# A change to a kernel

A Trainium2 kernel in Tile. Each change is traced through the code before it is run; then its result is given, and at the end why.

## The inputs

From the reference program:

~~~python
D_MODEL = 1024
BATCH = 1
SEQ = 256
DEPTH = 2
GRID_W = 64
CTX_LEN = 256
N_EVEN = (DEPTH + 1) // 2
N_ODD = DEPTH // 2
MIX_WIDTH = D_MODEL
DA_HEADS = 4
DA_DK = 64
DA_DV = 2 * DA_DK
MLA_HEADS = 4
MLA_NOPE = 128
MLA_ROPE = 64
MLA_V = 128
MLA_Q_LORA = 256
MLA_KV_LORA = 128
EV_IN = 3 * DA_HEADS * 2 * DA_DK + MLA_Q_LORA + MLA_KV_LORA + MLA_ROPE
NA_HEADS = 16
NA_DH = 64
NA_KH = 8
NA_KW = 16
D_FF = -(-8 * D_MODEL // (3 * 256)) * 256
ROPE_THETA = 10000.0
Q_BLOCK = 128
EPS = 1e-6
NEG_INF = -1e30
CHUNK = 64
PE_DIM = 256
M_HEADS = 4
M_DK = 256
M_DV = 256
M_QK = M_HEADS * M_DK
M_V = M_HEADS * M_DV
CONV_K = 4
R_HEADS = 4
R_DK = 256
R_DV = 512
R_QK = R_HEADS * R_DK
R_V = R_HEADS * R_DV
ROPE_BASE = 10000.0
D_FF_2 = 4 * D_MODEL
IN_SIZES = (M_QK, M_QK, M_V, M_V, M_HEADS, M_HEADS, R_QK, R_QK, R_V, R_V, D_MODEL, D_MODEL)
N_IN = M_QK * 2 + M_V * 2 + M_HEADS * 2 + R_QK * 2 + R_V * 2 + D_MODEL * 2
F_GATE_OFFSET = M_QK * 2 + M_V * 2 + M_HEADS
def setup_inputs(seed=0):
    out = dict(first_inputs(seed))
    for name, value in second_inputs(seed + 1).items():
        if name != "x":
            out[name + "_2"] = value
    return out
def setup_inputs(seed=0):
    import zlib
    import numpy as np
    out = dict(_drawn_inputs(seed))
    spreads = {}
    factors = {'da_q_g': 5.784,
     'da_k_g': 5.042,
     'da_lq1': 200.0,
     'da_lk1': 3.212,
     'da_lq2': 3.305,
     'mla_q_a_g': 8.0,
     'mla_kv_a_g': 5.48,
     'mla_q_g': 8.0,
     'mla_k_g': 8.0,
     'mla_kr_g': 8.0,
     'na_q_g': 8.0,
     'na_k_g': 8.0,
     'na_rpb': 5.832,
     'conv_b_2': 8.0,
     'm_norm_g_2': 3.234,
     'r_norm_g_2': 3.182,
     'b_ff2_2': 3.392,
     'norm3_g_2': 21.02,
     'b_ff1_2': 3.148}
    for name, (base, spread) in spreads.items():
        noise = np.random.default_rng([zlib.crc32(name.encode()), seed]).standard_normal(out[name].shape)
        drawn = base * np.exp(spread * noise) if base else spread * noise
        out[name] = __import__('jax').numpy.asarray(drawn.astype(out[name].dtype))
    for name, factor in factors.items():
        out[name] = (out[name] * factor).astype(out[name].dtype)
    return out
~~~

## The kernel

This version passes the check below. Parts that the changes do not touch are left out, as marked.

~~~python
import math
import numpy as np
import concourse.bacc as bacc
import concourse.bass as bass
import concourse.tile as tile
from concourse import mybir
from concourse.bass_utils import run_bass_kernel_spmd
F32 = mybir.dt.float32
FR = mybir.dt.float32r
AF = mybir.ActivationFunctionType
OP = mybir.AluOpType
X = mybir.AxisListType.X
PSUM = bass.MemoryType.PSUM
P = 128
D = 1024
EPS = 1e-6
NEG = -1e30
FT = 22
TOK = (2, 3, 0, 1)
WIN = {}
for _n, _b in (("mq", 2), ("mk", 2), ("mv", 2), ("mo", 2), ("rq", 2), ("rk", 2), ("rv", 4), ("rg", 4), ("gm", 2), ("gr", 2)):
    WIN[_n] = (sum(b for _, b in WIN.values()), _b)
WIN_AT = {"mq": 0, "mk": 1024, "mv": 2048, "mo": 3072, "rq": 4104, "rk": 5128, "rv": 6152, "rg": 8200, "gm": 10248, "gr": 11272}
COLS = (
    ("mod_b0", 48), ("mod_b1", 48), ("mix_g0", 8), ("mix_g1", 8), ("ffn_g0", 8), ("ffn_g1", 8),
    ("q_a_g", 2), ("kv_a_g", 1), ("mq_g", 1), ("mk_g", 1), ("da_o_g", 1), ("na_q_g", 1), ("na_k_g", 1),
    ("n1g0", 8), ("n1g1", 8), ("n2g0", 8), ("n2g1", 8), ("n3g0", 8), ("n3g1", 8),
    ("b_mq0", 8), ("b_mk0", 8), ("b_rq0", 8), ("b_rk0", 8), ("b_mq1", 8), ("b_mk1", 8), ("b_rq1", 8), ("b_rk1", 8),
    ("cw0", 64), ("cw1", 64), ("cb0", 16), ("cb1", 16), ("mng0", 8), ("mng1", 8), ("rng0", 16), ("rng1", 16),
    ("bf0", 32), ("bf1", 32),
)
ROWS = (
    ("da_q", 64), ("da_qs", 64), ("da_k", 64), ("da_ks", 64), ("ml_q", 64), ("ml_qs", 64), ("ml_k", 64), ("ml_ks", 64),
    ("lq1", 64), ("lk1", 64), ("lq2", 64), ("lk2", 64), ("gb0", 8), ("gb1", 8),
)
def offsets(spec):
    at, out = 0, {}
    for n, w in spec:
        out[n] = (at, w)
        at += w
    return out, at
COL_AT, NCOL = offsets(COLS)
ROW_AT, NROW = offsets(ROWS)
class Act:
    def __init__(self, net, kt, ntok):
        self.wide = ntok == 512
        n = (kt + 3) // 4
        self.h = [net.slot([P, 4, 512], FR) for _ in range(n)]
        self.l = [net.slot([P, 4, 512], FR) for _ in range(n)] if self.wide else self.h
        self.ntok = ntok
    def hi(self, k, t):
        return self.h[k // 4][:, k % 4, t * P:(t + 1) * P]
    def lo(self, k, t):
        o = 0 if self.wide else 256
        return self.l[k // 4][:, k % 4, o + t * P:o + (t + 1) * P]
    def hin(self, k, n, t):
        return self.h[k // 4][:, k % 4:k % 4 + n, t * P:(t + 1) * P]
    def lon(self, k, n, t):
        o = 0 if self.wide else 256
        return self.l[k // 4][:, k % 4:k % 4 + n, o + t * P:o + (t + 1) * P]
    def m2(self, k):
        v = self.h[k // 4][:, k % 4:k % 4 + 2, :]
        return v[:, :, 0:256], v[:, :, 256:512]
    def mhi(self, k):
        return self.h[k // 4][:, k % 4, :self.ntok]
    def mlo(self, k):
        o = 0 if self.wide else 256
        return self.l[k // 4][:, k % 4, o:o + self.ntok]
class Net:
    def __init__(self, tc, a, dbg=None):
        self.tc, self.nc, self.a = tc, tc.nc, a
        self.dbg = dbg or (lambda *x: None)
        self.n = 0
        self.turn = 0
        self.pool_share = 3
    def uid(self, s):
        self.n += 1
        return f"{s}{self.n}"
    def slot(self, shape, dt=F32):
        return self.slots.tile(shape, dt, name=self.uid("a"), tag="a")
    def s2(self, shape=(P, 512), dt=F32):
        return self.scr.tile(list(shape), dt, name=self.uid("s"), tag="s")
    def tiny(self, n, dt=F32):
        return self.tin.tile([P, n], dt, name=self.uid("t"), tag="t" if n <= 16 else f"t{n}")
    def mm(self):
        return self.ps.tile([P, 512], F32, name=self.uid("m"), tag="mm", bufs=4)
    def at(self):
        return self.ps.tile([P, 512], F32, name=self.uid("q"), tag="at", bufs=3)
    def ob(self):
        return self.ps.tile([P, 512], F32, name=self.uid("o"), tag="o", bufs=1)
    def col(self, name, k=None):
        o, w = COL_AT[name]
        return self.pcol[:, o:o + w] if k is None else self.pcol[:, o + k:o + k + 1]
    def row(self, name):
        o, w = ROW_AT[name]
        return self.prow[:, o:o + w]
    def chunk(self, src, k0, nk, n):
        nc = self.nc
        raw = self.wp.tile([P, nk, n], F32, name=self.uid("wr"), tag="wr", bufs=4)
        nc.sync.dma_start(raw, src[:, k0:k0 + nk, :])
        hi = self.wp.tile([P, nk, n], FR, name=self.uid("wh"), tag="wh", bufs=5)
        lo = self.wp.tile([P, nk, n], FR, name=self.uid("wl"), tag="wl", bufs=5)
        nc.scalar.copy(hi, raw)
        self.turn += 1
        e = nc.gpsimd if self.turn % self.pool_share == 0 else nc.vector
        e.tensor_tensor(lo, raw, hi.bitcast(F32), op=OP.subtract)
        return hi, lo
    def mm3(self, out, ah, al, bh, bl, first, last):
        nc = self.nc
        nc.tensor.matmul(out, ah, bh, start=first, stop=False)
        nc.tensor.matmul(out, ah, bl, start=False, stop=False)
        nc.tensor.matmul(out, al, bh, start=False, stop=last)
    def gemm(self, src, kt, n, toks, evac, order="k", first=0):
        chunks = [(k, min(2, kt - k)) for k in range(0, kt, 2)]
        chunks = chunks[first // 2:] + chunks[:first // 2]
        outs = [None] * len(toks)
        ws = []
        def run(i, c):
            act, ta, t = toks[i]
            if c == 0:
                outs[i] = self.mm()
            o = outs[i][:, :n]
            (k0, nk), (wh, wl) = chunks[c], ws[c]
            end = c == len(chunks) - 1
            for j in range(nk):
                self.mm3(o, act.hi(k0 + j, ta), act.lo(k0 + j, ta), wh[:, j, :], wl[:, j, :], c == 0 and j == 0, end and j == nk - 1)
            if end:
                evac(t, o)
# ... lines 129 to 154 left out
    def transpose(self, srcs):
        o = self.at()
        for j, s in enumerate(srcs):
            self.nc.tensor.transpose(o[:, j * P:(j + 1) * P], s, self.ident)
        return o
    def split(self, o, n, act, k, t, scale=None, gains=None):
        nc = self.nc
        src = o[:, :n * P].rearrange("p (j t) -> p j t", t=P)
# ... lines 163 to 175 left out
    def rsqrt(self, var, n):
        r = self.tiny(n)
        self.nc.gpsimd.tensor_tensor(r, var, self.mhalf[:, :n], op=OP.pow)
        return r
    def rstd(self, x):
        nc = self.nc
        ss = self.tiny(2)
        for j in range(2):
            junk = self.s2()
            nc.scalar.activation(junk, x[:, j * 512:(j + 1) * 512], AF.Square, scale=1 / 32, accum_out=ss[:, j:j + 1])
        m = self.tiny(1)
        nc.vector.scalar_tensor_tensor(m, ss[:, 0:1], EPS, ss[:, 1:2], op0=OP.add, op1=OP.add)
        return self.rsqrt(m, 1)
    def normed(self, x, act, t, a, b=None):
        nc = self.nc
        r = self.rstd(x)
        for j in range(2):
# ... lines 193 to 199 left out
            for i in range(4):
# ... lines 201 to 204 left out
                else:
                    nc.scalar.activation(y[:, c], o[:, c], AF.Identity, scale=a[:, k:k + 1], bias=b[:, k:k + 1])
            y = y.rearrange("p (j t) -> p j t", t=P)
            h = act.hin(4 * j, 4, t)
            nc.scalar.copy(h, y)
            nc.vector.tensor_tensor(act.lon(4 * j, 4, t), y, h.bitcast(F32), op=OP.subtract)
    def raw(self, o):
        r = self.s2()[:, :o.shape[1]]
        self.nc.scalar.copy(r, o)
        return r
    def head_rms(self, o, g, d):
        nc = self.nc
        sq = self.s2()
        nc.scalar.activation(sq[:, :g * d], o, AF.Square)
        ss = self.tiny(g)
        nc.vector.tensor_reduce(ss, sq[:, :g * d].rearrange("p (g d) -> p g d", d=d), axis=X, op=OP.add)
        m = self.tiny(g)
        nc.vector.tensor_scalar(m, ss, 1.0 / d, EPS, op0=OP.mult, op1=OP.add)
        return self.rsqrt(m, g)
    def scaled(self, o, r, g, d):
        y = self.s2()
        self.nc.vector.tensor_tensor(y[:, :g * d].rearrange("p (g d) -> p g d", d=d), o.rearrange("p (g d) -> p g d", d=d),
                                     r[:, :, None].to_broadcast([P, g, d]), op=OP.mult)
        return y
    def rope(self, q, tab, t, g, gain):
# ... lines 230 to 245 left out
        return y
    def softmax(self, o, n, scale, sums):
        nc = self.nc
        mx = self.tiny(1)
        nc.vector.tensor_reduce(mx, o[:, :n], axis=X, op=OP.max)
        nm = self.tiny(1)
        nc.vector.tensor_scalar(nm, mx, -scale, None, op0=OP.mult)
        e = self.s2()
        nc.scalar.activation(e[:, :n], o[:, :n], AF.Exp, scale=scale, bias=nm, accum_out=sums)
        return e
    def pv(self, out, e, n, vs):
        nc = self.nc
        nk = n // P
        o = self.transpose([e[:, i * P:(i + 1) * P] for i in range(nk)])
        pt = self.s2()
        self.turn2 = getattr(self, "turn2", 0) + 1
        if self.turn2 % 2:
            nc.scalar.copy(pt[:, :n], o[:, :n])
        else:
            nc.vector.tensor_copy(pt[:, :n], o[:, :n])
        for i in range(nk):
            nc.tensor.matmul(out, pt[:, i * P:(i + 1) * P], vs[i], start=(i == 0), stop=(i == nk - 1))
    def gates(self, l, idx, conds):
        nc = self.nc
        gt = self.slot([P, 2, D])
        for c in range(conds):
            for j in range(2):
                o = self.at()
                for i in range(4):
                    k = idx * 8 + 4 * j + i
                    s = self.mod[l][:, c, k:k + 1]
                    nc.tensor.transpose(o[:, i * P:(i + 1) * P], s.to_broadcast([P, P]), self.ident)
                nc.scalar.copy(gt[:, c, j * 512:(j + 1) * 512], o)
        return gt
    def modulation(self, l, k0, k1, conds, pool=(), early=False):
        nc = self.nc
        m, acc = self.mod[l], self.macc
        for k in range(k0, k1):
            if early:
                if k % 2 == 0:
                    w2 = self.slot([P, 2, D])
                    nc.sync.dma_start(w2, self.a["mod_w"][l, k:k + 2].rearrange("k p d -> p k d"))
                w = w2[:, k % 2, :]
            else:
                w = self.wp.tile([P, D], F32, name=self.uid("mw"), tag="mw", bufs=2)
                nc.sync.dma_start(w, self.a["mod_w"][l, k])
            for c in range(conds):
                for j in range(2):
                    s = slice(j * 512, (j + 1) * 512)
                    out = w[:, s] if c == conds - 1 else self.s2()
                    ac = acc[:, l, j, c, k:k + 1]
                    if (k, c) in pool:
                        nc.gpsimd.tensor_tensor(out, w[:, s], self.cb[:, c, s], op=OP.mult)
                        nc.scalar.activation(out, out, AF.Copy, accum_out=ac)
                    else:
                        nc.vector.scalar_tensor_tensor(out, w[:, s], 1.0, self.cb[:, c, s], op0=OP.mult, op1=OP.mult, accum_out=ac)
        o, _ = COL_AT[f"mod_b{l}"]
        for c in range(conds):
            nc.vector.tensor_tensor(m[:, c, k0:k1], acc[:, l, 0, c, k0:k1], acc[:, l, 1, c, k0:k1], op=OP.add)
            nc.vector.tensor_tensor(m[:, c, k0:k1], m[:, c, k0:k1], self.pcol[:, o + k0:o + k1], op=OP.add)
    def affine(self, l, shift, g, c):
        a = self.tiny(8)
        m = self.mod[l]
        self.nc.vector.scalar_tensor_tensor(a, m[:, c, shift * 8 + 8:shift * 8 + 16], 1.0, g, op0=OP.add, op1=OP.mult)
        return a, m[:, c, shift * 8:shift * 8 + 8]
    def add_gated(self, xt, gate):
        def evac(nb):
            def f(t, o):
                x, c = xt(t)
                s = slice(nb * 512, (nb + 1) * 512)
                tmp = self.s2()
                self.nc.vector.tensor_tensor(tmp, o, gate[:, c, s], op=OP.mult)
                self.nc.gpsimd.tensor_tensor(x[:, s], x[:, s], tmp, op=OP.add)
            return f
        return evac
    def run(self):
        tc, nc, a = self.tc, self.nc, self.a
        with tc.tile_pool(name="k", bufs=1) as self.kp, tc.tile_pool(name="w", bufs=1) as self.wp, \
                tc.tile_pool(name="a", bufs=12) as self.slots, tc.tile_pool(name="s", bufs=12) as self.scr, \
                tc.tile_pool(name="t", bufs=24) as self.tin, \
                tc.tile_pool(name="ps", bufs=1, space=PSUM) as self.ps:
            self.constants()
            self.first()
            self.second()
    def const(self, name, shape):
        t = self.kp.tile(shape, F32, name=name, tag=name)
        self.nc.sync.dma_start(t, self.a[name])
        return t
    def constants(self):
        nc = self.nc
        self.cb = self.slot([P, 2, D])
        nc.sync.dma_start(self.cb[:, 0, :], self.a["c"].to_broadcast([P, D]))
        nc.sync.dma_start(self.cb[:, 1, :], self.a["c_ctx"].to_broadcast([P, D]))
        nc.scalar.activation(self.cb, self.cb, AF.Silu)
        self.mhalf = self.kp.tile([P, 16], F32, name="mhalf")
        nc.vector.memset(self.mhalf, -0.5)
        self.macc = self.kp.tile([P, 2, 2, 2, 48], F32, name="macc")
        self.mod = [self.kp.tile([P, 2, 48], F32, name=f"mod{l}") for l in range(2)]
        self.pcol = self.const("pcol", [P, NCOL])
        self.modulation(0, 0, 16, 2, {(k, 1) for k in range(16) if k % 3}, early=True)
        self.load_x()
        self.prow = self.const("prow", [P, NROW])
        self.ident = self.const("ident", [P, P])
    def load_x(self):
        self.x = self.slot([P, 2, D])
        self.ctx = self.slot([P, 2, D])
        for t in range(2):
            self.nc.sync.dma_start(self.ctx[:, t, :], self.a["ctx"][t])
        for t in range(2):
            self.nc.sync.dma_start(self.x[:, t, :], self.a["x"][t])
    def token(self, t):
        return (self.x[:, t, :], 0) if t < 2 else (self.ctx[:, t - 2, :], 1)
    def first(self):
        nc, a = self.nc, self.a
        cs = self.const("cs", [P, 2, 2, 64])
        tabs = {}
        for n in ("da_q", "da_k", "ml_q", "ml_k"):
            c = self.kp.tile([P, 2, 64], F32, name="c" + n)
            s = self.kp.tile([P, 2, 64], F32, name="s" + n)
            nc.gpsimd.tensor_tensor(c, cs[:, 0], self.row(n)[:, None, :].to_broadcast([P, 2, 64]), op=OP.mult)
            nc.gpsimd.tensor_tensor(s, cs[:, 1], self.row(n + "s")[:, None, :].to_broadcast([P, 2, 64]), op=OP.mult)
            tabs[n] = (c, s)
        lam = self.lam()
        aff = [self.affine(0, 0, self.col("mix_g0"), c) for c in range(2)]
        h = Act(self, 8, 512)
        for t in TOK:
            x, c = self.token(t)
            self.normed(x, h, t, *aff[c])
        y = self.even(h, tabs, lam)
        self.dbg("mod0", self.mod[0])
        self.load_x()
        gate = self.gates(0, 2, 2)
        ev = self.add_gated(self.token, gate)
        for nb in range(2):
            self.gemm(a["w_out"][0, nb], 8, 512, [(y, t, t) for t in TOK], ev(nb), first=4)
        self.dbg("x_mix0", self.x)
        self.dbg("c_mix0", self.ctx)
        aff = [self.affine(0, 3, self.col("ffn_g0"), c) for c in range(2)]
        h = Act(self, 8, 512)
        for t in TOK:
            x, c = self.token(t)
            self.normed(x, h, t, *aff[c])
        later = [lambda: self.modulation(0, 40, 48, 2)]
        later += [lambda k=k: self.modulation(1, k, k + 4, 2) for k in range(0, 16, 4)]
        later += [lambda k=k: self.modulation(1, k, k + 8, 1) for k in range(16, 48, 8)]
        self.swiglu(0, h, TOK, [4, 4, 3], 2, later)
        self.dbg("x_0", self.x)
        self.dbg("c_0", self.ctx)
        aff = [self.affine(1, 0, self.col("mix_g1"), c) for c in range(2)]
        hx, hc = Act(self, 8, 256), Act(self, 8, 256)
        for t in TOK:
            x, c = self.token(t)
            self.normed(x, hx if t < 2 else hc, t % 2, *aff[c])
        y = self.odd(hx, hc)
        gate = self.gates(1, 2, 1)
        ev = self.add_gated(self.token, gate)
        for nb in range(2):
            self.gemm(a["w_out"][1, nb], 8, 512, [(y, t, t) for t in range(2)], ev(nb), first=4)
        self.dbg("x_mix1", self.x)
        aff = self.affine(1, 3, self.col("ffn_g1"), 0)
        h = Act(self, 8, 256)
        for t in range(2):
            self.normed(self.x[:, t, :], h, t, *aff)
        self.swiglu(1, h, range(2), [11], 1)
        self.dbg("x_1", self.x)
    def lam(self):
        nc = self.nc
        s = self.tiny(2)
        for i, (q, k) in enumerate((("lq1", "lk1"), ("lq2", "lk2"))):
            junk = self.s2()
            nc.vector.scalar_tensor_tensor(junk[:, :64], self.row(q), 1.0, self.row(k), op0=OP.mult, op1=OP.mult,
                                           accum_out=s[:, i:i + 1])
        e = self.tiny(2)
        nc.scalar.activation(e, s, AF.Exp)
        lam = self.kp.tile([P, 1], F32, name="lam")
        nc.vector.scalar_tensor_tensor(lam, e[:, 0:1], 0.8 - 0.6 * math.exp(-0.3 * 0), e[:, 1:2], op0=OP.add, op1=OP.subtract)
        return lam
    def even(self, h, tabs, lam):
# ... lines 424 to 427 left out
        def qk(dst, name):
            def f(t, o):
                o = self.raw(o)
                q = self.scaled(o, self.head_rms(o, 8, 64), 8, 64)
                y = self.rope(q.rearrange("p (g d) -> p g d", d=64), tabs[name], t, 8, self.row(name))
                o2 = self.transpose([y[:, i * P:(i + 1) * P] for i in range(4)])
                nc.scalar.copy(dst[:, :, t * P:(t + 1) * P], o2.rearrange("p (j t) -> p j t", t=P))
            return f
        cT = Act(self, 3, 512)
        rT = self.slot([P, 4, 512])
        def low(t, o):
# ... lines 439 to 442 left out
            for i, (c0, n) in enumerate(parts):
                nc.scalar.activation(junk[:, c0:c0 + n], o[:, c0:c0 + n], AF.Square, scale=n ** -0.5, accum_out=ss[:, i:i + 1])
            m = self.tiny(3)
            nc.vector.tensor_scalar(m, ss, EPS, None, op0=OP.add)
            r = self.rsqrt(m, 3)
            q = self.s2()
            for i, (c0, n) in enumerate(parts):
                nc.vector.tensor_scalar(q[:, c0:c0 + n], o[:, c0:c0 + n], r[:, i:i + 1], None, op0=OP.mult)
            k = self.rope(q[:, 384:448].rearrange("p (g d) -> p g d", d=64), tabs["ml_k"], t, 1, self.row("ml_k"))
            nc.gpsimd.tensor_copy(k[:, 64:128], k[:, 0:64])
            o2 = self.transpose([q[:, 0:P], q[:, P:2 * P], q[:, 2 * P:3 * P], k[:, 0:P]])
# ... lines 454 to 464 left out
        def uq(b):
            def f(t, o):
                o = self.raw(o)
                q = self.scaled(o, self.head_rms(o, 2, 192), 2, 192)[:, :384].rearrange("p (g d) -> p g d", d=192)
                y = self.rope(q[:, :, 128:192], tabs["ml_q"], t, 2, self.row("ml_q"))
                o2 = self.transpose([q[:, 0, 0:P], q[:, 1, 0:P], y[:, 0:P]])
                nc.scalar.activation(qT[:, 2 * b:2 * b + 2, t * P:(t + 1) * P], o2[:, :256].rearrange("p (j t) -> p j t", t=P),
                                     AF.Copy, scale=self.col("mq_g"))
                nc.vector.tensor_copy(rT[:, b, t * P:(t + 1) * P], o2[:, 256:384])
            return f
# ... lines 475 to 516 left out
    def diff_attend(self, y, dqT, dkT, dv, lam):
        nc = self.nc
        og = self.kp.tile([P, 1], F32, name="og")
        nc.vector.tensor_scalar(og, self.col("da_o_g"), 1.0 - (0.8 - 0.6 * math.exp(-0.3 * 0)), None, op0=OP.mult)
        for t in TOK:
            k0 = 0 if t < 2 else 256
# ... lines 523 to 543 left out
            o2 = self.transpose([q[:, i * P:(i + 1) * P] for i in range(4)])
            self.split(o2, 4, y, 0, t, scale=og)
    def odd(self, hx, hc):
        nc, a = self.nc, self.a
# ... lines 548 to 552 left out
        qg = self.kp.tile([P, 1], F32, name="qg")
        nc.vector.tensor_scalar(qg, self.col("na_q_g"), 64 ** -0.5, None, op0=OP.mult)
        def qk(dst, g):
            def f(t, o):
                o = self.raw(o)
                q = self.scaled(o, self.head_rms(o, 8, 64), 8, 64)
                o2 = self.transpose([q[:, i * P:(i + 1) * P] for i in range(4)])
                nc.scalar.activation(dst[:, :, t * P:(t + 1) * P], o2.rearrange("p (j t) -> p j t", t=P), AF.Copy, scale=g)
            return f
        y = Act(self, 8, 256)
        for b in range(2):
            self.gemm(a["od"][2 + b], 8, 512, ct + xt, qk(kT[b], self.col("na_k_g")))
            self.gemm(a["od"][b], 8, 512, xt, qk(qT[:, 4 * b:4 * b + 4, :], qg))
            self.gemm(a["od"][4 + b], 8, 512, xt + ct, lambda t, o, b=b: nc.scalar.copy(vt[b][:, t, :], o))
            for t in range(2):
                out = self.ob()
                sm = self.tiny(8)
                for q4 in range(2):
                    bias = self.wp.tile([P, 4, 256], F32, name=self.uid("bi"), tag="wr", bufs=4)
                    nc.sync.dma_start(bias, a["rpb"][t, 2 * b + q4])
                    for i in range(4):
                        hh = 4 * q4 + i
                        pr, r = hh // 2, slice((hh % 2) * 64, (hh % 2) * 64 + 64)
                        o = self.mm() if hh % 2 else self.at()
                        nc.tensor.matmul(o, qT[r, 4 * b + pr, t * P:(t + 1) * P], kT[b][r, pr, :], start=True, stop=True)
                        nc.vector.tensor_tensor(o[:, :256], o[:, :256], bias[:, i, :], op=OP.add)
                        e = self.softmax(o, 512, 1.0, sm[:, hh:hh + 1])
                        self.pv(out[:, hh * 64:hh * 64 + 64], e, 512, [vt[b][:, j, hh * 64:hh * 64 + 64] for j in range(4)])
# ... lines 581 to 585 left out
        return y
    def swiglu(self, l, h, tiles, parts, conds, later=()):
        nc, a = self.nc, self.a
        n = h.ntok
# ... lines 590 to 592 left out
        for nb in parts:
            hid = Act(self, 2 * nb, n)
            for b in range(nb):
                box = {}
                def evac(i, o, b=b, box=box, hid=hid):
                    if (i % 2 if n == 512 else i) == 0:
                        box[0] = self.s2(o.shape)
                        nc.scalar.activation(box[0], o, AF.Silu)
                        return
                    s = box.pop(0)
                    nc.vector.tensor_tensor(s, s, o, op=OP.mult)
                    hi, lo = (hid.mhi(2 * b + i // 2), hid.mlo(2 * b + i // 2)) if n == 512 else hid.m2(2 * b)
                    nc.scalar.copy(hi, s)
                    e = nc.gpsimd if (b + i // 2) % 2 else nc.vector
                    e.tensor_tensor(lo, s, hi.bitcast(F32), op=OP.subtract)
                self.gemm_t(a["ffi"][l, b0 + b], 8, h, (0, 2, 1, 3) if n == 512 else (0, 1, 2, 3), evac)
                if later:
                    later.pop(0)()
            if ev is None:
                ev = self.add_gated(self.token, self.gates(l, 5, conds))
            for nb2 in range(2):
                src = a["ffo"][l, nb2][:, 2 * b0:2 * (b0 + nb), :]
                self.gemm(src, 2 * nb, 512, [(hid, t, t) for t in tiles], ev(nb2))
            b0 += nb
    def bias_row(self, l, at, n=512):
        b = self.s2()
        self.nc.sync.dma_start(b[:, :n], self.a["brow"][l:l + 1, at:at + n].to_broadcast([P, n]))
        return b
    def second(self):
        nc, a = self.nc, self.a
        self.onesm = self.kp.tile([P, P], F32, name="onesm")
        nc.vector.memset(self.onesm, 1.0)
        self.tri = self.const("tri", [P, P])
        self.negm = self.const("negm", [P, P])
        self.posm = self.const("posm", [P, P])
        self.decay = self.const("decay", [P, 4, 256])
        self.rcs = self.const("rcs", [P, 2, 256])
        for l in range(2):
            self.layer(l)
        x = self.x
        for t in range(2):
            r = self.rstd(x[:, t, :])
            for j in range(2):
                g = self.s2()
                nc.sync.dma_start(g, a["final_g"][:, j * 512:(j + 1) * 512].to_broadcast([P, 512]))
                o = self.s2()
                nc.vector.scalar_tensor_tensor(o, x[:, t, j * 512:(j + 1) * 512], r, g, op0=OP.mult, op1=OP.mult)
                nc.sync.dma_start(a["out"][t, :, j * 512:(j + 1) * 512], o)
    def layer(self, l):
        nc, a = self.nc, self.a
        x = self.x
        xt = lambda act: [(act, 0, 0), (act, 1, 1)]
        win = lambda n, b: a["win"][l, WIN[n][0] + b]
        h = Act(self, 8, 256)
        for t in range(2):
            self.normed(x[:, t, :], h, t, self.col(f"n1g{l}"))
        def conv(dst, name, c0):
            def evac(b):
                def f(i, o):
                    acc = self.s2((P, 2, 256))
                    z = self.s2((P, 2, 256))
                    for j in range(2):
                        k = 4 * b + 2 * i + j
                        ch = c0 + k
                        w = lambda q: self.col(f"cw{l}", q * 16 + ch)
                        nc.scalar.activation(z[:, j, :], o[:, j, :], AF.Identity, bias=self.col(f"b_{name}{l}", k))
                        nc.vector.tensor_scalar(acc[:, j, :], z[:, j, :], w(3), self.col(f"cb{l}", ch), op0=OP.mult, op1=OP.add)
                        for q in (2, 1, 0):
                            s = 3 - q
                            nc.vector.scalar_tensor_tensor(acc[:, j, s:], z[:, j, :256 - s], w(q), acc[:, j, s:], op0=OP.mult, op1=OP.add)
                    nc.scalar.activation(z, acc, AF.Tanh, scale=0.5)
                    k = 4 * b + 2 * i
                    nc.vector.scalar_tensor_tensor(dst[:, k:k + 2, :], z, 1.0, acc, op0=OP.add, op1=OP.mult)
                return f
            for b in range(2):
                self.gemm_t(win(name, b), 8, h, range(4), evac(b))
        mv = self.slot([P, 2, D])
        for b in range(2):
            bias = self.bias_row(l, b * 512)
            self.gemm(win("mv", b), 8, 512, xt(h), lambda t, o, b=b, bias=bias: nc.vector.tensor_tensor(
                mv[:, t, b * 512:(b + 1) * 512], o, bias, op=OP.add))
        gt = self.gate_scores(l, h)
        mq, mk = self.slot([P, 8, 256]), self.slot([P, 8, 256])
        conv(mq, "mq", 0)
        conv(mk, "mk", 8)
        dt, em = self.mlstm_decay(gt)
        ym = self.slot([P, 2, D])
        for hd in range(4):
            o = self.at()
            for k in range(2):
                nc.tensor.matmul(o[:, :256], mk[:, 2 * hd + k, 0:P], mq[:, 2 * hd + k, :], start=(k == 0), stop=(k == 1))
# ... lines 684 to 688 left out
            for t in range(2):
# ... lines 690 to 700 left out
                sc, b = self.layernorm(o[:, 0:256], r)
                nc.scalar.activation(ym[:, t, c], o[:, 0:256], AF.Identity, scale=sc, bias=b)
        mo = self.slot([P, 2, D])
        self.tanh_gate(mo, l, "mo", 1024, h)
# ... lines 705 to 710 left out
        for t in range(2):
            for b in range(2):
                o = self.transpose([ym[:, t, b * 512 + i * P:b * 512 + (i + 1) * P] for i in range(4)])
                self.split(o, 4, yT, 4 * b, t, gains=self.col(f"mng{l}")[:, 4 * b:4 * b + 4])
        mg = self.slot([P, 2, D])
        self.tanh_gate(mg, l, "gm", 6144, h)
# ... lines 717 to 722 left out
        def turn(dst, name):
            def evac(b):
                def f(i, o):
                    k = 4 * b + 2 * i
                    z, cz, sz = (self.s2((P, 2, 256)) for _ in range(3))
                    for j in range(2):
                        nc.scalar.activation(z[:, j, :], o[:, j, :], AF.Identity, bias=self.col(f"b_{name}{l}", k + j))
                    nc.vector.tensor_tensor(cz, z, cosb, op=OP.mult)
                    nc.gpsimd.tensor_tensor(sz, z, sinb, op=OP.mult)
                    nc.vector.tensor_tensor(dst[:, k, :], cz[:, 0, :], sz[:, 1, :], op=OP.subtract)
                    nc.vector.tensor_tensor(dst[:, k + 1, :], sz[:, 0, :], cz[:, 1, :], op=OP.add)
                return f
# ... lines 735 to 739 left out
        for b in range(4):
            bias = self.bias_row(l, 2048 + b * 512)
            self.gemm(win("rv", b), 8, 512, xt(h), lambda t, o, b=b, bias=bias: nc.vector.tensor_tensor(
                rv[b // 2][:, t, (b % 2) * 512:(b % 2) * 512 + 512], o, bias, op=OP.add))
        yr = [None] * 4
        for hd in range(4):
# ... lines 746 to 754 left out
            for t in range(2):
# ... lines 756 to 761 left out
                y = self.s2()
                nc.scalar.activation(y, o, AF.Identity, scale=sc, bias=b)
                yn.append(y)
            bias = self.bias_row(l, 4096 + hd * 512)
            act = yr[hd] = Act(self, 4, 256)
            def rg(t, o, hd=hd, yn=yn, bias=bias, act=act):
                z, th = self.s2(), self.s2()
                nc.vector.tensor_tensor(z, o, bias, op=OP.add)
                nc.scalar.activation(th, z, AF.Tanh, scale=0.5)
                nc.vector.scalar_tensor_tensor(z, th, 1.0, z, op0=OP.add, op1=OP.mult)
                nc.gpsimd.tensor_tensor(z, z, yn[t], op=OP.mult)
                o2 = self.transpose([z[:, i * P:(i + 1) * P] for i in range(4)])
                self.split(o2, 4, act, 0, t, gains=self.col(f"rng{l}")[:, 4 * hd:4 * hd + 4])
# ... lines 775 to 778 left out
        def merge(b):
            def f(t, o):
                c = slice(b * 512, (b + 1) * 512)
                nc.vector.scalar_tensor_tensor(gr[:, t, c], gr[:, t, c], 1.0, o, op0=OP.add, op1=OP.mult)
                nc.gpsimd.tensor_tensor(mg[:, t, c], mg[:, t, c], gr[:, t, c], op=OP.add)
            return f
# ... lines 785 to 787 left out
        for t in range(2):
            for b in range(2):
                o = self.transpose([mg[:, t, b * 512 + i * P:b * 512 + (i + 1) * P] for i in range(4)])
                self.split(o, 4, mT, 4 * b, t, scale=0.5)
        def add_x(b):
            def f(t, o):
                c = slice(b * 512, (b + 1) * 512)
                nc.vector.tensor_tensor(x[:, t, c], x[:, t, c], o, op=OP.add)
            return f
# ... lines 797 to 800 left out
        for t in range(2):
            self.normed(x[:, t, :], h, t, self.col(f"n2g{l}"))
        for b in range(2):
            bias = self.s2()
            nc.sync.dma_start(bias, a["b_ff2"][l:l + 1, b * 512:(b + 1) * 512].to_broadcast([P, 512]))
            for t in range(2):
                c = slice(b * 512, (b + 1) * 512)
                nc.gpsimd.tensor_tensor(x[:, t, c], x[:, t, c], bias, op=OP.add)
        hid = Act(self, 32, 256)
        for b in range(8):
            def evac(i, o, b=b):
                k = 4 * b + 2 * i
                u, v = self.s2((P, 2, 256)), self.s2((P, 2, 256))
                for j in range(2):
                    nc.scalar.activation(u[:, j, :], o[:, j, :], AF.Identity, bias=self.col(f"bf{l}", k + j))
                nc.vector.scalar_tensor_tensor(v, u, 0.0, u, op0=OP.max, op1=OP.mult)
                hi, lo = hid.m2(k)
                nc.scalar.copy(hi, v)
                e = nc.gpsimd if i % 2 else nc.vector
                e.tensor_tensor(lo, v, hi.bitcast(F32), op=OP.subtract)
# ... lines 821 to 825 left out
        for t in range(2):
            self.normed(x[:, t, :], h, t, self.col(f"n3g{l}"))
        pT = Act(self, 2, 256)
        for t in range(2):
# ... lines 830 to 836 left out
        def gate(b):
            def f(t, o):
                c = slice(b * 512, (b + 1) * 512)
                th = self.s2()
                nc.scalar.activation(th, o, AF.Tanh, scale=0.5)
                nc.vector.scalar_tensor_tensor(th, th, 1.0, pe[:, t, c], op0=OP.add, op1=OP.mult)
                nc.vector.scalar_tensor_tensor(x[:, t, c], th, 0.5, x[:, t, c], op0=OP.mult, op1=OP.add)
            return f
# ... lines 845 to 847 left out
    def tanh_gate(self, dst, l, name, at, h):
        nc = self.nc
        for b in range(2):
            bias = self.bias_row(l, at + b * 512)
            def f(t, o, b=b, bias=bias):
                z = self.s2()
                nc.vector.tensor_tensor(z, o, bias, op=OP.add)
                nc.scalar.activation(dst[:, t, b * 512:(b + 1) * 512], z, AF.Tanh, scale=0.5)
            self.gemm(self.a["win"][l, WIN[name][0] + b], 8, 512, [(h, 0, 0), (h, 1, 1)], f)
    def layernorm(self, o, r):
# ... lines 858 to 865 left out
        else:
            nc.vector.tensor_scalar(v, mv[:, 1:2], r, r, op0=OP.mult, op1=OP.mult)
            nc.vector.tensor_scalar(v, v, EPS, None, op0=OP.add)
        s = self.rsqrt(v, 1)
        sc = self.tiny(1)
        if r is None:
            nc.vector.tensor_scalar(sc, s, 0.5, None, op0=OP.mult)
        else:
            nc.vector.tensor_scalar(sc, s, r, 0.5, op0=OP.mult, op1=OP.mult)
        b = self.tiny(1)
        nc.vector.tensor_scalar(b, mv[:, 0:1], sc, -1.0, op0=OP.mult, op1=OP.mult)
        return sc, b
    def gate_scores(self, l, h):
        nc = self.nc
        raw = self.wp.tile([P, 8, 8], F32, name=self.uid("wg"), tag="wr", bufs=4)
        nc.sync.dma_start(raw, self.a["wgate"][l])
        wh, wl = self.s2((P, 8, 8), FR), self.s2((P, 8, 8), FR)
        nc.scalar.copy(wh, raw)
        nc.vector.tensor_tensor(wl, raw, wh.bitcast(F32), op=OP.subtract)
        gt = self.tin.tile([P, 2, 8], F32, name=self.uid("gt"), tag="t")
        for t in range(2):
            o = self.at()
            for k in range(8):
                self.mm3(o[:, :8], h.hi(k, t), h.lo(k, t), wh[:, k, :], wl[:, k, :], k == 0, k == 7)
            nc.vector.tensor_tensor(gt[:, t, :], o[:, :8], self.row(f"gb{l}"), op=OP.add)
        return gt
    def mlstm_decay(self, gt):
        nc = self.nc
        v, g = nc.vector, lambda: self.tin.tile([P, 2, 4], F32, name=self.uid("u"), tag="t")
        li, f = gt[:, :, 0:4], gt[:, :, 4:8]
        na, e, d, s, s2, q, mn, lf = (g() for _ in range(8))
        v.scalar_tensor_tensor(na, f, -1.0, f, op0=OP.mult, op1=OP.min)
        nc.scalar.activation(e, na, AF.Exp)
        v.tensor_scalar(d, e, 2.0, None, op0=OP.add)
        v.reciprocal(d, d)
        v.tensor_tensor(s, e, d, op=OP.mult)
        v.tensor_tensor(s2, s, s, op=OP.mult)
        v.tensor_scalar(q, s2, 1 / 17, None, op0=OP.mult)
        for n in (15, 13, 11, 9, 7, 5, 3):
            v.scalar_tensor_tensor(q, q, 1 / n, s2, op0=OP.add, op1=OP.mult)
        v.scalar_tensor_tensor(q, q, 1.0, s, op0=OP.add, op1=OP.mult)
        v.tensor_scalar(mn, f, 0.0, None, op0=OP.min)
        v.scalar_tensor_tensor(lf, q, -2.0, mn, op0=OP.mult, op1=OP.add)
        o = self.at()
        nc.tensor.matmul(o[:, 0:4], self.tri, lf[:, 0, :], start=True, stop=True)
        nc.tensor.matmul(o[:, 4:8], self.onesm, lf[:, 0, :], start=True, stop=False)
        nc.tensor.matmul(o[:, 4:8], self.tri, lf[:, 1, :], start=False, stop=True)
        F, A, M = g(), g(), g()
        v.tensor_copy(F.rearrange("p a b -> p (a b)"), o[:, 0:8])
        v.tensor_tensor(A, li, F, op=OP.subtract)
        def spread(src):
            dg = self.s2((P, 4, P))
            v.tensor_tensor(dg, self.ident[:, None, :].to_broadcast([P, 4, P]), src[:, :, None].to_broadcast([P, 4, P]), op=OP.mult)
            o = self.at()
            nc.tensor.matmul(o, self.onesm, dg.rearrange("p a b -> p (a b)"), start=True, stop=True)
            return o.rearrange("p (a b) -> p a b", b=P)
        red = [self.tiny(4) for _ in range(3)]
        for i in range(2):
            o = spread(A[:, i, :])
            m = self.s2((P, 4, P))
            v.tensor_tensor(m, o, self.negm[:, None, :].to_broadcast([P, 4, P]), op=OP.add)
            v.tensor_reduce(red[i], m, axis=X, op=OP.max)
            if i == 0:
                v.tensor_reduce(red[2], o, axis=X, op=OP.max)
        v.tensor_scalar(M[:, 0, :], red[0], 0.0, None, op0=OP.max)
        v.scalar_tensor_tensor(M[:, 1, :], red[1], 0.0, red[2], op0=OP.max, op1=OP.max)
        dt = self.slot([P, 4, 384])
        for j in range(2):
            o = spread(M[:, j, :])
            m = self.s2((P, 4, P))
            v.tensor_tensor(m, o, self.posm[:, None, :].to_broadcast([P, 4, P]), op=OP.add)
            c = (0, 256)[j]
            for h in range(4):
                nc.scalar.activation(dt[:, h, c:c + P], m[:, h, :], AF.Exp, scale=-1.0, bias=A[:, j, h:h + 1])
                if j:
                    nc.scalar.activation(dt[:, h, P:256], o[:, h, :], AF.Exp, scale=-1.0, bias=A[:, 0, h:h + 1])
        mt, em = g(), self.tiny(8)
        v.tensor_tensor(mt, F, M, op=OP.add)
        nc.scalar.activation(em, mt.rearrange("p a b -> p (a b)"), AF.Exp, scale=-1.0)
        return dt, em
class _Shift:
    def __init__(self, act, k):
        self.act, self.k = act, k
    def hi(self, k, t):
        return self.act.hi(k + self.k, t)
    def lo(self, k, t):
        return self.act.lo(k + self.k, t)
class _Cat:
    def __init__(self, acts):
        self.acts = acts
    def hi(self, k, t):
        return self.acts[k // 4].hi(k % 4, t)
    def lo(self, k, t):
        return self.acts[k // 4].lo(k % 4, t)
def blocks(w, n):
    k, m = w.shape[-2:]
    w = w.reshape(w.shape[:-2] + (k // P, P, m // n, n))
    r = len(w.shape) - 4
    return np.ascontiguousarray(w.transpose(tuple(range(r)) + (r + 2, r + 1, r, r + 3)))
def cols(v):
    return v.reshape(-1, P).T
def layout(i):
    f = {k: np.asarray(v) for k, v in i.items()}
    o = {}
    o["c"] = f["c"].reshape(1, D)
    o["c_ctx"] = f["c_ctx"].reshape(1, D)
    o["x"] = f["x"].reshape(2, P, D)
    o["ctx"] = f["ctx"].reshape(2, P, D)
    o["mod_w"] = f["mod_w"].transpose(0, 2, 1).reshape(2, 48, P, D)
    o["w_out"] = blocks(f["w_out"], 512)
    o["ev0"] = blocks(f["ev_w_in"][0][:, :1536], 512)
# ... lines 977 to 979 left out
    o["od"] = blocks(f["od_w_in"][0], 512)
    w = f["ffn_w_in"].reshape(2, D, 2, FT // 2, 256).transpose(0, 1, 3, 2, 4).reshape(2, D, 2 * FT * P)
    o["ffi"] = blocks(w, 512)
    o["ffo"] = blocks(f["ffn_w_out"], 512)
# ... lines 984 to 992 left out
    o["wpe"] = blocks(f["w_pe_2"], 512)
    o["p"] = f["p_2"].reshape(2, 2, P, 256)
    o["b_ff2"] = f["b_ff2_2"]
    o["final_g"] = f["final_g_2"].reshape(1, D)
    b = f["b_in_2"]
    o["brow"] = np.concatenate([b[:, WIN_AT[n]:WIN_AT[n] + 512 * WIN[n][1]] for n in ("mv", "mo", "rv", "rg", "gm", "gr")], axis=1)
# ... lines 999 to 1004 left out
    rpb = np.where(ok[None], f["na_rpb"][0][:, dr, dc], np.float32(NEG))
    o["rpb"] = rpb.reshape(4, 4, 2, P, 256).transpose(2, 0, 3, 1, 4)
    pc = {}
    for l in range(2):
        pc[f"mod_b{l}"] = cols(f["mod_b"][l])
        pc[f"mix_g{l}"] = cols(f["norm_mix_g"][l])
        pc[f"ffn_g{l}"] = cols(f["norm_ffn_g"][l])
        pc[f"n1g{l}"], pc[f"n2g{l}"], pc[f"n3g{l}"] = (cols(f[n][l]) for n in ("norm1_g_2", "norm2_g_2", "norm3_g_2"))
        for n in ("mq", "mk", "rq", "rk"):
            pc[f"b_{n}{l}"] = cols(b[l, WIN_AT[n]:WIN_AT[n] + 1024])
        pc[f"cw{l}"] = cols(f["conv_w_2"][l])
        pc[f"cb{l}"] = cols(f["conv_b_2"][l])
        pc[f"mng{l}"] = cols(f["m_norm_g_2"][l])
        pc[f"rng{l}"] = cols(f["r_norm_g_2"][l])
        pc[f"bf{l}"] = cols(f["b_ff1_2"][l])
    pc["q_a_g"], pc["kv_a_g"] = cols(f["mla_q_a_g"][0]), cols(f["mla_kv_a_g"][0])
    pc["mq_g"], pc["mk_g"], pc["da_o_g"] = cols(f["mla_q_g"][0][:P]), cols(f["mla_k_g"][0]), cols(f["da_out_g"][0])
    for n in ("na_q_g", "na_k_g"):
        pc[n] = cols(np.concatenate([f[n][0], f[n][0]]))
    o["pcol"] = np.concatenate([pc[n] for n, _ in COLS], axis=1)
    swap = np.arange(64).reshape(2, 2, 16)[:, ::-1].reshape(64)
    pr = {}
    for n, v in (("da_q", f["da_q_g"][0]), ("da_k", f["da_k_g"][0]), ("ml_q", f["mla_q_g"][0][P:]), ("ml_k", f["mla_kr_g"][0])):
        pr[n], pr[n + "s"] = v, v[swap]
    for n in ("lq1", "lk1", "lq2", "lk2"):
        pr[n] = f["da_" + n][0]
    for l in range(2):
        pr[f"gb{l}"] = b[l, 4096:4104]
    row = np.concatenate([pr[n] for n, _ in ROWS])
    o["prow"] = np.broadcast_to(row[None], (P, NROW))
    t = np.arange(256)
    inv = 10000.0 ** (-np.arange(0, 32, 2) / 32)
    ar, ac = (t // 64)[:, None] * inv, (t % 64)[:, None] * inv
    co = np.concatenate([np.cos(ar), np.cos(ar), np.cos(ac), np.cos(ac)], axis=1)
    si = np.concatenate([-np.sin(ar), np.sin(ar), -np.sin(ac), np.sin(ac)], axis=1)
    o["cs"] = np.stack([co, si]).reshape(2, 2, P, 64).transpose(2, 0, 1, 3).astype(np.float32)
    inv = 10000.0 ** (-np.arange(0, 256, 2) / 256)
    ang = inv[:, None] * t[None, :]
    o["rcs"] = np.stack([np.cos(ang), np.sin(ang)], axis=1).astype(np.float32)
    s, u = np.arange(P)[:, None], np.arange(256)[None, :]
    lg = np.log(1.0 - 2.0 ** (-5.0 - np.arange(4)))
    dec = np.where(u >= s, np.exp(np.maximum(u - s, 0)[None] * lg[:, None, None]), 0.0) * 256 ** -0.5
    o["decay"] = dec.transpose(1, 0, 2).astype(np.float32)
    low = np.arange(P)[None, :] <= np.arange(P)[:, None]
    o["tri"] = low.T.astype(np.float32)
    o["negm"] = np.where(low, 0.0, NEG).astype(np.float32)
    o["posm"] = np.where(low.T, 0.0, -NEG).astype(np.float32)
    o["ident"] = np.eye(P, dtype=np.float32)
    return {k: np.ascontiguousarray(v) for k, v in o.items()}
def kernel(**inputs):
    arrays = layout(inputs)
    nc = bacc.Bacc("TRN2", target_bir_lowering=False, num_devices=1)
    a = {n: nc.dram_tensor(n, v.shape, mybir.dt.from_np(v.dtype), kind="ExternalInput").ap() for n, v in arrays.items()}
    a["out"] = nc.dram_tensor("out", (2, P, D), F32, kind="ExternalOutput").ap()
    with tile.TileContext(nc) as tc:
        Net(tc, a).run()
    r = run_bass_kernel_spmd(nc, [arrays], core_ids=[0])
    return r.results[0]["out"].reshape(1, 256, D)
~~~

## The check

Each version is built for the chip and then run in the instruction-level simulator with its race detector on. The run must end, and the outputs must be finite and agree with the reference within bounds. A version can fail by a data race, a semaphore race, a deadlock, NaN or inf, wrong values, a read of memory that it has not written, or a refusal by the build. The simulator fills memory that was never written with NaN and refuses most reads of bytes that still belong to an earlier tile. Tile gives a tile its slot at its first write; tiles of one tag take their slots in the order in which the code first writes them, while other ready work may be reordered; a deadlock over slots is found when the kernel is built.

## Change 1, to the kernel above

~~~diff
--- before.py
+++ after.py
@@ -287,12 +287,12 @@
                     nc.sync.dma_start(w2, self.a["mod_w"][l, k:k + 2].rearrange("k p d -> p k d"))
                 w = w2[:, k % 2, :]
             else:
-                w = self.wp.tile([P, D], F32, name=self.uid("mw"), tag="mw", bufs=2)
+                w = self.kp.tile([P, D], F32, name=self.uid("mw"), tag="mw", bufs=2)
                 nc.sync.dma_start(w, self.a["mod_w"][l, k])
             for c in range(conds):
                 for j in range(2):
                     s = slice(j * 512, (j + 1) * 512)
-                    out = w[:, s] if c == conds - 1 else self.s2()
+                    out = w[:, s] if c == conds - 1 else self.kp.tile([P, 512], F32, name=self.uid("mj"), tag="mj", bufs=2)
                     ac = acc[:, l, j, c, k:k + 1]
                     if (k, c) in pool:
                         nc.gpsimd.tensor_tensor(out, w[:, s], self.cb[:, c, s], op=OP.mult)
@@ -320,15 +320,16 @@
         return evac
     def run(self):
         tc, nc, a = self.tc, self.nc, self.a
-        with tc.tile_pool(name="k", bufs=1) as self.kp, tc.tile_pool(name="w", bufs=1) as self.wp, \
-                tc.tile_pool(name="a", bufs=12) as self.slots, tc.tile_pool(name="s", bufs=12) as self.scr, \
-                tc.tile_pool(name="t", bufs=24) as self.tin, \
-                tc.tile_pool(name="ps", bufs=1, space=PSUM) as self.ps:
-            self.constants()
-            self.first()
-            self.second()
+        with tc.tile_pool(name="k", bufs=1) as self.keep, tc.tile_pool(name="w", bufs=1) as self.wp, \
+                tc.tile_pool(name="a", bufs=12) as self.slots, tc.tile_pool(name="s", bufs=14) as self.scr, \
+                tc.tile_pool(name="t", bufs=24) as self.tin, tc.tile_pool(name="ps", bufs=1, space=PSUM) as self.ps:
+            with tc.tile_pool(name="k1", bufs=1) as self.kp:
+                self.constants()
+                self.first()
+            with tc.tile_pool(name="k2", bufs=1, reuse_waits="tile") as self.kp:
+                self.second()
     def const(self, name, shape):
-        t = self.kp.tile(shape, F32, name=name, tag=name)
+        t = (self.keep if name in ("pcol", "ident") else self.kp).tile(shape, F32, name=name, tag=name)
         self.nc.sync.dma_start(t, self.a[name])
         return t
     def constants(self):
@@ -337,7 +338,7 @@
         nc.sync.dma_start(self.cb[:, 0, :], self.a["c"].to_broadcast([P, D]))
         nc.sync.dma_start(self.cb[:, 1, :], self.a["c_ctx"].to_broadcast([P, D]))
         nc.scalar.activation(self.cb, self.cb, AF.Silu)
-        self.mhalf = self.kp.tile([P, 16], F32, name="mhalf")
+        self.mhalf = self.keep.tile([P, 16], F32, name="mhalf")
         nc.vector.memset(self.mhalf, -0.5)
         self.macc = self.kp.tile([P, 2, 2, 2, 48], F32, name="macc")
         self.mod = [self.kp.tile([P, 2, 48], F32, name=f"mod{l}") for l in range(2)]
@@ -627,6 +628,7 @@
         self.posm = self.const("posm", [P, P])
         self.decay = self.const("decay", [P, 4, 256])
         self.rcs = self.const("rcs", [P, 2, 256])
+        self.pool_share = 2
         for l in range(2):
             self.layer(l)
         x = self.x
@@ -656,7 +658,7 @@
                         ch = c0 + k
                         w = lambda q: self.col(f"cw{l}", q * 16 + ch)
                         nc.scalar.activation(z[:, j, :], o[:, j, :], AF.Identity, bias=self.col(f"b_{name}{l}", k))
-                        nc.vector.tensor_scalar(acc[:, j, :], z[:, j, :], w(3), self.col(f"cb{l}", ch), op0=OP.mult, op1=OP.add)
+                        nc.scalar.activation(acc[:, j, :], z[:, j, :], AF.Identity, scale=w(3), bias=self.col(f"cb{l}", ch))
                         for q in (2, 1, 0):
                             s = 3 - q
                             nc.vector.scalar_tensor_tensor(acc[:, j, s:], z[:, j, :256 - s], w(q), acc[:, j, s:], op0=OP.mult, op1=OP.add)
~~~

### Trace

1. The diff in order.
 - `modulation`: the late weight tile `mw` (tag "mw", 2 bufs, 4096 B each) moves from `wp` to `kp`; the junk output for `c != conds - 1` moves from tag "s" to a new tag "mj" in `kp` (2 bufs, 2048 B each).
 - `run`: the outer pool "k" becomes `self.keep`; "s" grows from 12 to 14 bufs; `self.kp` is "k1" around `constants` and `first`, then "k2" (with `reuse_waits="tile"`) around `second`.
 - `const`: only "pcol" and "ident" go to `keep`; every other name goes to the current `kp`.
 - `mhalf` goes to `keep`.
 - `second`: `pool_share` becomes 2.
 - `conv`: the first tap moves from VectorE `tensor_scalar` to a ScalarE Identity activation.

2. `mw`. Trips: k=40 takes slot 0, k=41 slot 1, and k=42 reuses slot 0 after its readers. The last late call is `modulation(1, 40, 48, 1)`, inside `first`, where `kp` is k1. The early call (k=0..15) uses `slot` for its weights. No call appears in `second`, so no late k1 write comes from here.

3. `mj`. With conds=2, c=0 writes two junk tiles per k, j=0 and j=1. For c=0 only the VectorE branch is taken in the early call, since the pool set holds only (k, 1). In the early call nobody reads this junk; its reuse is write after write on VectorE, which Tile tracks. With conds=1, c == conds-1 and `out` is `w[:, s]`. This closes.

4. Space, in bytes per partition.
 - Before, "k": macc 1536, mods 768, mhalf 64, pcol 520×4=2080, prow 784×4=3136, ident 512, cs 1024, eight tables 4096, lam, og and qg 12, and the second part's 512×4+4096+2048=8192; about 21420.
 - Before, the others: "w" 16384+40960+8192=65536, "a" 98304, "s" 24576, "t" about 1536. Total about 211372, against about 208 KiB.
 - After, in `first`: keep 2656, "w" 57344, "a" 98304, "s" 28672, "t" 1536, k1 1536+768+4096+8192+3136+1024+4096+12=22860. Total again 211372.
 - In `second`, k2 is 8192 and fits inside what k1 had. On the printed tiles the space is unchanged.

5. ScalarE tap. `scale=w(3)` and `bias=self.col(...)` are [128,1] fp32 columns of `pcol`, which is in `keep`. The Trainium skill's ScalarE page says ACTIVATE computes func(scale·in + bias) and allows per-partition pointer operands for both. `z` is written by ScalarE just before and read by ScalarE; Tile records that dependency. The value is z·w3+cb as before. The VectorE taps then follow through Tile's tracking of `acc`. Legal and equivalent.

6. `pool_share = 2`. In `chunk`, every second subtract runs on GpSimd. Its operands `lo`, `raw` and `hi` are SBUF tiles, so the GpSimd ban on PSUM is not touched. Only the balance alters.

7. Question: which names created under k1 are still read in `second`?
 - `self.x` is in "a"; `pcol`, `ident` and `mhalf` are in `keep`.
 - `mod`, `macc`, `lam` and the tables are read by `first` in the printed lines.
 - `prow`: `self.prow = self.const("prow", [P, NROW])` runs in `constants`, when `kp` is k1, and "prow" is not in `("pcol", "ident")`.
 - The reader in `second` is `gate_scores`: `nc.vector.tensor_tensor(gt[:, t, :], o[:, :8], self.row(f"gb{l}"), op=OP.add)`, and `row` returns `self.prow[:, o:o + w]`.
 No printed line copies or reloads `prow` under k2. The tile is read after its pool has closed, in layers 0 and 1.

8. Does k2 meet those bytes? Placing tags in the order of creation, k1 holds macc 0–1536, mods to 2304, mj to 6400, prow 6400–9536. In k2, the four masks fill 0–2048, decay 2048–6144, rcs 6144–8192. So rcs covers the front of prow (6400–8192). The gb columns, 768..783, lie at 9472–9536, beyond k2, so their own bytes would perhaps not be overwritten. That does not close it, because ownership goes by tile.

9. What the release does. A tile's release depends on all its accessors. The accessors of `prow` include `gate_scores(0, h)` and `gate_scores(1, h)`. The DMA `self.rcs = self.const("rcs", ...)` needs the bytes of `prow` released, and so waits for `gate_scores(1, h)`. That reads `h` normed from `x` after layer 0. Layer 0's `x` passes through `turn`, whose rotary products take `cosb` and `sinb`; their binding is left out, but `rcs` is the only rotary table made in `second`. So rcs waits for layer 1, layer 1 waits for layer 0, and layer 0 waits for rcs: a cycle.

10. Would another placement save it? If the reuse waited on the whole of k1, `onesm` and `tri` would wait too, and `mlstm_decay` of layer 0 needs both before layer 1 starts; the cycle is the same. Only a layout in which no k2 tile meets prow would escape. If instead the release were fixed at the close of k1, the later read would be of a released tile, which might be refused at build or by the simulator.

11. Weighing. The space, the ScalarE tap, `mw`, `mj` and the engine split close. The stale `prow` in k1 is certain on every schedule. By the rule that a release waits for all accessors, it first shows as a slot cycle found at the build; a refused stale read or a builder error are the lesser alternatives. The forecast is a deadlock.

Verdict before the run: it deadlocks (chance of passing: 5 in 100).

### Result

The version deadlocked.

~~~text
DeadlockException: Deadlock detected!
Tile m2424_11143 (needed by I-11144, InstMatmult from kernel.py::110) is waiting for a slot of tag 'mm' of pool 'ps' (bufs=4); all of that tag's slots are held by m2379_10936, m2380_10943, m2396_11018, m2397_11025.
Tile wh2444_11241 (needed by I-11243, InstTensorCopy from kernel.py::103) is waiting for a slot of tag 'wh' of pool 'w' (bufs=5); all of that tag's slots are held by wh2422_11139, wh2427_11159, wh2430_11177, wh2433_11195, wh2439_11221.
Tile wr2459_11319 (needed by I-11320, InstDMACopy from kernel.py::100) is waiting for a slot of tag 'wr' of pool 'w' (bufs=4); all of that tag's slots are held by wr2443_11239, wr2446_11257, wr2449_11275, wr2454_11299.
If the tiles on a line above must be live at the same time, raise bufs= for their tag or give some of them another tag.
  line 1061, in kernel: with tile.TileContext(nc) as tc:
~~~

## Trying a fix

Step 9 found it: `prow` in k1 closes a cycle through `rcs`. The mm holders m2379, m2380, m2396 and m2397 are likely outputs awaiting that rotary table; m2424, wh2444 and wr2459 queue behind them. Keeping `prow` cures that; more bufs would not.

~~~diff
--- before.py
+++ after.py
@@ -330,5 +330,5 @@
                 self.second()
     def const(self, name, shape):
-        t = (self.keep if name in ("pcol", "ident") else self.kp).tile(shape, F32, name=name, tag=name)
+        t = (self.keep if name in ("pcol", "prow", "ident") else self.kp).tile(shape, F32, name=name, tag=name)
         self.nc.sync.dma_start(t, self.a[name])
         return t
~~~

With `prow` in `keep`, the printed readers left on k1 tiles all lie in `first`, so `rcs` no longer waits for `gate_scores(1, h)`. The 3136 bytes only change pools: keep grows to 5792, k1 falls to 19724, and the total of 211372 stays below the limit of about 208 KiB. The 8192 bytes of k2 still fit. What remains is a left-out line that reads a k1 tile late, or a second cycle so far hidden; both look unlikely. Chance of passing: 90 in 100.

The patched version passed the check.

The run confirms that keeping `prow` out of k1 ends the stall; the patched version was not run on a chip. It cures the fault and adds no order. The words "closes a cycle through `rcs`" rest on the left-out binding of `cosb` and `sinb`, and the pass does not single out that tile. Nor do the mm holders point to it: m2379 and m2396 stand 17 names apart, which fits `tanh_gate` (four chunks of three names, two outputs, two `z` tiles and one bias) and not `turn`, which makes three "s" tiles for each output. The names from m2397 to m2424 fit the printed transposes between the gates "mo" and "gm". On that count, an inference because lines between are left out, the holders are outputs of "mo" and come before `turn`, so the words "likely outputs awaiting that rotary table" are not supported; the tile that waits for `prow` may be one that `mlstm_decay` needs. The patch gives up reusing the 3136 bytes of `prow` in `second`, where the printed lines need only gb0 and gb1.

## Why change 1 failed

The rule comes from Tile: a tile's release depends on all its accessors, and a tile placed on its bytes waits for that release. If an early layer needs the new tile while a later layer still reads the old one, and that read depends on the early layer, the wait cannot end. In the passing kernel one pool "k" stayed open over both parts, so nothing reused the bytes of `prow`.

On a chip. The build stops while the instructions are being ordered, so no program exists and nothing reaches a chip.

The trace in hindsight. Step 7 decided it, finding prow in "k1" with a reader in `second`; step 9 turned that into the cycle. Step 2's "k=40 takes slot 0" rests on left-out lines: `gates(0, 2, 2)` and `affine(0, 3, ...)` need columns 16 to 39, whose computation is not printed. Step 8's offsets assume placement in creation order, and step 9's link from `turn` to rcs is a guess at a left-out binding, while the names of the mm holders suggest a stall ahead of `turn`. The first result settles the alternative left open in steps 10 and 11, a refused stale read, in favour of a cycle. The pass of the patched version bears out prow as the tile that closes it, but does not confirm rcs as the waiting tile.

To carry over. When a pool that spanned two phases is split into one closed pool per phase, list every tile made in the first phase and search the second for its readers, including reads through helpers such as `row`. A late reader holds the tile's release, and a reused address can close a cycle.
